# Last feed-forward block and final RMS norm: where the row scale is applied, and a reworked closing tail

A Trainium2 kernel in Tile, reviewed for correctness before it was run.

## The reference

~~~python
import jax, jax.numpy as jnp
from jax import lax
import numpy as np
D_MODEL = 1024
BATCH = 1
SEQ = 256
DEPTH = 2
CHUNK = 64
WINDOW = 128
WIN_CHUNKS = WINDOW // CHUNK
BAND = (WIN_CHUNKS + 1) * CHUNK
HEAD_DIM = 64
ATTN_WIDTH = D_MODEL // 2
N_Q_HEADS = ATTN_WIDTH // HEAD_DIM
N_KV_HEADS = N_Q_HEADS // 4
KV_WIDTH = N_KV_HEADS * HEAD_DIM
LRU_WIDTH = D_MODEL
LRU_BLOCKS = 16
LRU_BLOCK = LRU_WIDTH // LRU_BLOCKS
CONV_WIDTH = 4
LRU_C = 8.0
N_MEM = 256
MEM_HEADS = 4
MEM_WIDTH = D_MODEL // 2
MEM_HEAD_DIM = MEM_WIDTH // MEM_HEADS
N_BRANCH = 3
D_FF = 11 * D_MODEL // 4
EPS = 1e-6
IN_WIDTH = ATTN_WIDTH + 2 * KV_WIDTH + 2 * LRU_WIDTH + MEM_WIDTH + N_BRANCH * D_MODEL
kernel_name = 'hybrid_swa_rglru_memory_macaron'
def rmsnorm(x, g):
    x32 = x.astype(jnp.float32)
    y = x32 * lax.rsqrt(jnp.mean(x32 * x32, axis=-1, keepdims=True) + EPS)
    return (y * g.astype(jnp.float32)).astype(x.dtype)
def swiglu(h, w_gate, w_up, w_down):
    return (jax.nn.silu(h @ w_gate) * (h @ w_up)) @ w_down
def alibi_slopes(n):
    return jnp.asarray(np.array([2.0 ** (-8.0 * (i + 1) / n) for i in range(n)], dtype=np.float32))
def window_attention(q, k, v, sinks):
    B, S = q.shape[0], q.shape[1]
    nc = S // CHUNK
    G = N_Q_HEADS // N_KV_HEADS
    pad = WIN_CHUNKS * CHUNK
    kp = jnp.pad(k, ((0, 0), (pad, 0), (0, 0), (0, 0))).reshape(B, nc + WIN_CHUNKS, CHUNK, N_KV_HEADS, HEAD_DIM)
    vp = jnp.pad(v, ((0, 0), (pad, 0), (0, 0), (0, 0))).reshape(B, nc + WIN_CHUNKS, CHUNK, N_KV_HEADS, HEAD_DIM)
    kb = jnp.concatenate([kp[:, j:j + nc] for j in range(WIN_CHUNKS + 1)], axis=2)
    vb = jnp.concatenate([vp[:, j:j + nc] for j in range(WIN_CHUNKS + 1)], axis=2)
    qb = q.reshape(B, nc, CHUNK, N_KV_HEADS, G, HEAD_DIM)
    s = jnp.einsum('bcqkgd,bcskd->bckgqs', qb, kb).astype(jnp.float32) * (HEAD_DIM ** -0.5)
    qi = jnp.arange(CHUNK) + pad
    kj = jnp.arange(BAND)
    dist = jnp.abs(qi[:, None] - kj[None, :]).astype(jnp.float32)
    slopes = alibi_slopes(N_Q_HEADS).reshape(N_KV_HEADS, G)
    s = s - slopes[:, :, None, None] * dist
    key_chunk = jnp.arange(nc)[:, None] - WIN_CHUNKS + kj[None, :] // CHUNK
    valid = key_chunk >= 0
    s = jnp.where(valid[None, :, None, None, None, :], s, -jnp.inf)
    sink = sinks.astype(jnp.float32).reshape(N_KV_HEADS, G)[None, None, :, :, None, None]
    m = jnp.maximum(jnp.max(s, axis=-1, keepdims=True), sink)
    p = jnp.exp(s - m)
    p = p / (jnp.sum(p, axis=-1, keepdims=True) + jnp.exp(sink - m))
    o = jnp.einsum('bckgqs,bcskd->bcqkgd', p.astype(v.dtype), vb)
    return o.reshape(B, S, ATTN_WIDTH)
def rglru_branch(xr, yr, conv_w, conv_b, wa, ba, wx, bx, lam):
    B, S = xr.shape[0], xr.shape[1]
    xc = lax.conv_general_dilated(xr, conv_w[:, None, :].astype(xr.dtype), window_strides=(1,),
                                  padding=[(CONV_WIDTH - 1, 0)],
                                  dimension_numbers=('NWC', 'WIO', 'NWC'),
                                  feature_group_count=LRU_WIDTH) + conv_b
    xb = xc.reshape(B, S, LRU_BLOCKS, LRU_BLOCK)
    r = jax.nn.sigmoid((jnp.einsum('bshi,hij->bshj', xb, wa).reshape(B, S, LRU_WIDTH) + ba).astype(jnp.float32))
    gi = jax.nn.sigmoid((jnp.einsum('bshi,hij->bshj', xb, wx).reshape(B, S, LRU_WIDTH) + bx).astype(jnp.float32))
    log_a = -LRU_C * r * jax.nn.softplus(-lam.astype(jnp.float32))
    a = jnp.exp(log_a)
    mult = jnp.sqrt(jnp.maximum(1.0 - jnp.exp(2.0 * log_a), 0.0))
    mult = jnp.where(jnp.arange(S)[None, :, None] == 0, 1.0, mult)
    b = mult * gi * xc.astype(jnp.float32)
    def combine(left, right):
        al, bl = left
        ar, br = right
        return al * ar, ar * bl + br
    _, h = lax.associative_scan(combine, (a, b), axis=1)
    return h.astype(xr.dtype) * jax.nn.gelu(yr)
def memory_attention(cq, mem_n, w_mem_kv):
    B, S = cq.shape[0], cq.shape[1]
    M = mem_n.shape[1]
    kv = mem_n @ w_mem_kv
    k = kv[..., :MEM_WIDTH].reshape(B, M, MEM_HEADS, MEM_HEAD_DIM)
    v = kv[..., MEM_WIDTH:].reshape(B, M, MEM_HEADS, MEM_HEAD_DIM)
    q = cq.reshape(B, S, MEM_HEADS, MEM_HEAD_DIM)
    s = jnp.einsum('bshd,bmhd->bhsm', q, k).astype(jnp.float32) * (MEM_HEAD_DIM ** -0.5)
    p = jax.nn.softmax(s, axis=-1).astype(v.dtype)
    return jnp.einsum('bhsm,bmhd->bshd', p, v).reshape(B, S, MEM_WIDTH)
def setup_inputs(seed: int = 0) -> dict:
    key = jax.random.key(seed)
    ks = jax.random.split(key, 32)
    f32 = jnp.float32
    def nrm(k, shape, fan_in):
        return jax.random.normal(k, shape, f32) * (fan_in ** -0.5)
    def gain(k, shape):
        return 1.0 + 0.05 * jax.random.normal(k, shape, f32)
    u = jax.random.uniform(ks[20], (DEPTH, LRU_WIDTH), f32, 0.9, 0.999)
    a0 = u ** (1.0 / LRU_C)
    lam = jnp.log(a0) - jnp.log1p(-a0)
    return {
        'x': jax.random.normal(ks[0], (BATCH, SEQ, D_MODEL), f32),
        'mem': jax.random.normal(ks[1], (BATCH, N_MEM, D_MODEL), f32),
        'ffn1_norm': gain(ks[2], (DEPTH, D_MODEL)),
        'ffn1_w_gate': nrm(ks[3], (DEPTH, D_MODEL, D_FF), D_MODEL),
        'ffn1_w_up': nrm(ks[4], (DEPTH, D_MODEL, D_FF), D_MODEL),
        'ffn1_w_down': nrm(ks[5], (DEPTH, D_FF, D_MODEL), D_FF),
        'mix_norm': gain(ks[6], (DEPTH, D_MODEL)),
        'w_in': nrm(ks[7], (DEPTH, D_MODEL, IN_WIDTH), D_MODEL),
        'gate_bias': 0.1 * jax.random.normal(ks[8], (DEPTH, N_BRANCH * D_MODEL), f32),
        'attn_sinks': 0.5 * jax.random.normal(ks[9], (DEPTH, N_Q_HEADS), f32),
        'w_attn_out': nrm(ks[10], (DEPTH, ATTN_WIDTH, D_MODEL), ATTN_WIDTH),
        'conv_w': nrm(ks[11], (DEPTH, CONV_WIDTH, LRU_WIDTH), CONV_WIDTH),
        'conv_b': 0.02 * jax.random.normal(ks[12], (DEPTH, LRU_WIDTH), f32),
        'lru_wa': nrm(ks[13], (DEPTH, LRU_BLOCKS, LRU_BLOCK, LRU_BLOCK), LRU_BLOCK),
        'lru_ba': 0.1 * jax.random.normal(ks[14], (DEPTH, LRU_WIDTH), f32),
        'lru_wx': nrm(ks[15], (DEPTH, LRU_BLOCKS, LRU_BLOCK, LRU_BLOCK), LRU_BLOCK),
        'lru_bx': 0.1 * jax.random.normal(ks[16], (DEPTH, LRU_WIDTH), f32),
        'lru_lambda': lam,
        'w_lru_out': nrm(ks[17], (DEPTH, LRU_WIDTH, D_MODEL), LRU_WIDTH),
        'mem_norm': gain(ks[18], (DEPTH, D_MODEL)),
        'w_mem_kv': nrm(ks[19], (DEPTH, D_MODEL, 2 * MEM_WIDTH), D_MODEL),
        'w_mem_out': nrm(ks[21], (DEPTH, MEM_WIDTH, D_MODEL), MEM_WIDTH),
        'w_out': nrm(ks[22], (DEPTH, D_MODEL, D_MODEL), D_MODEL),
        'ffn2_norm': gain(ks[23], (DEPTH, D_MODEL)),
        'ffn2_w_gate': nrm(ks[24], (DEPTH, D_MODEL, D_FF), D_MODEL),
        'ffn2_w_up': nrm(ks[25], (DEPTH, D_MODEL, D_FF), D_MODEL),
        'ffn2_w_down': nrm(ks[26], (DEPTH, D_FF, D_MODEL), D_FF),
        'final_norm': gain(ks[27], (D_MODEL,)),
    }
def reference(x, mem, ffn1_norm, ffn1_w_gate, ffn1_w_up, ffn1_w_down, mix_norm, w_in, gate_bias,
              attn_sinks, w_attn_out, conv_w, conv_b, lru_wa, lru_ba, lru_wx, lru_bx, lru_lambda,
              w_lru_out, mem_norm, w_mem_kv, w_mem_out, w_out, ffn2_norm, ffn2_w_gate, ffn2_w_up,
              ffn2_w_down, final_norm):
    B, S = x.shape[0], x.shape[1]
    o1 = ATTN_WIDTH
    o2 = o1 + KV_WIDTH
    o3 = o2 + KV_WIDTH
    o4 = o3 + LRU_WIDTH
    o5 = o4 + LRU_WIDTH
    o6 = o5 + MEM_WIDTH
    for l in range(DEPTH):
        x = x + 0.5 * swiglu(rmsnorm(x, ffn1_norm[l]), ffn1_w_gate[l], ffn1_w_up[l], ffn1_w_down[l])
        h = rmsnorm(x, mix_norm[l])
        proj = h @ w_in[l]
        q = proj[..., :o1].reshape(B, S, N_Q_HEADS, HEAD_DIM)
        k = proj[..., o1:o2].reshape(B, S, N_KV_HEADS, HEAD_DIM)
        v = proj[..., o2:o3].reshape(B, S, N_KV_HEADS, HEAD_DIM)
        xr = proj[..., o3:o4]
        yr = proj[..., o4:o5]
        cq = proj[..., o5:o6]
        g = jax.nn.sigmoid((proj[..., o6:] + gate_bias[l]).astype(jnp.float32)).astype(x.dtype)
        g = g.reshape(B, S, N_BRANCH, D_MODEL)
        br_attn = window_attention(q, k, v, attn_sinks[l]) @ w_attn_out[l]
        br_lru = rglru_branch(xr, yr, conv_w[l], conv_b[l], lru_wa[l], lru_ba[l], lru_wx[l], lru_bx[l],
                              lru_lambda[l]) @ w_lru_out[l]
        br_mem = memory_attention(cq, rmsnorm(mem, mem_norm[l]), w_mem_kv[l]) @ w_mem_out[l]
        merged = g[:, :, 0] * br_attn + g[:, :, 1] * br_lru + g[:, :, 2] * br_mem
        x = x + merged @ w_out[l]
        x = x + 0.5 * swiglu(rmsnorm(x, ffn2_norm[l]), ffn2_w_gate[l], ffn2_w_up[l], ffn2_w_down[l])
    return rmsnorm(x, final_norm)
_drawn_inputs = setup_inputs
def setup_inputs(seed=0):
    import zlib
    import numpy as np
    out = dict(_drawn_inputs(seed))
    spreads = {}
    factors = {'gate_bias': 3.988,
     'attn_sinks': 8.0,
     'lru_ba': 8.0,
     'lru_bx': 5.32,
     'mem_norm': 8.0,
     'conv_b': 2.963,
     'ffn2_norm': 4.248}
    for name, (base, spread) in spreads.items():
        noise = np.random.default_rng([zlib.crc32(name.encode()), seed]).standard_normal(out[name].shape)
        drawn = base * np.exp(spread * noise) if base else spread * noise
        out[name] = __import__('jax').numpy.asarray(drawn.astype(out[name].dtype))
    for name, factor in factors.items():
        out[name] = (out[name] * factor).astype(out[name].dtype)
    return out
~~~

## The kernel before

This version passed the check below.

~~~python
import numpy as np
import concourse.bass as bass
import concourse.bacc as bacc
import concourse.tile as tile
from concourse import mybir
from concourse.bass_utils import run_bass_kernel_spmd
F32 = mybir.dt.float32
F32R = mybir.dt.float32r
I32 = mybir.dt.int32
AF = mybir.ActivationFunctionType
ALU = mybir.AluOpType
AX = mybir.AxisListType
D = 1024
S = 256
DEPTH = 2
KT = D // 128
D_FF = 2816
FT = D_FF // 128
N_MEM = 256
NQ = 8
HB = 8
EPS = 1e-6
BIG = 1e30
NBLK = 2 * 1728
NSLAB = NBLK // HB
WIN_SCALE = 0.125
MEM_SCALE = 128.0 ** -0.5
AHEAD = 3
LOAD_AHEAD = 5
C_Q, C_K, C_V, C_XR, C_YR, C_CQ, C_G = 0, 512, 640, 768, 1792, 2816, 3328
VEC8 = ("ffn1_norm", "mix_norm", "ffn2_norm", "mem_norm", "conv_b", "lru_ba", "lru_bx", "lru_lambda")
def vec_layout():
    off, n = {}, 0
    for l in range(DEPTH):
        for v in VEC8:
            off[v, l] = n
            n += 8
        off["gate_bias", l] = n
        n += 24
        off["conv_w", l] = n
        n += 32
        off["attn_sinks", l] = n
        n += 8
    off["final_norm", 0] = n
    n += 8
    return off, n
VOFF, NVEC = vec_layout()
def cols(c):
    return slice(c, c + 128)
class Halves:
    def __init__(self, t, nm, n=KT):
        self.slots = [t.big(nm, F32R, (128, 4, 2, 256)) for _ in range((n + 3) // 4)]
    def both(self, k):
        return self.slots[k // 4][:, k % 4, :, :].rearrange("p a n -> p (a n)")
    def hi(self, k, n=1):
        return self.part(k, n, 0)
    def lo(self, k, n=1):
        return self.part(k, n, 1)
    def part(self, k, n, i):
        s = self.slots[k // 4]
        return s[:, k % 4, i, :] if n == 1 else s[:, k % 4:k % 4 + n, i, :]
class Trunk:
    def __init__(self, tc, xT, memT, wpack, pk, const, outT):
        self.tc, self.nc = tc, tc.nc
        self.xT, self.memT, self.wpack, self.pkd, self.constd, self.outT = xT, memT, wpack, pk, const, outT
        self.order = []
        self.prepped = 0
        self.wtiles = {}
        self.dmaed = 0
        self.stages = {}
        self.now = 0
        self.tasks = []
        self.uid = 0
    def name(self, s):
        self.uid += 1
        return f"{s}_{self.uid}"
    def pools(self, ctx):
        tc = self.tc
        e = ctx.enter_context
        self.pc = e(tc.tile_pool(name="const", bufs=1))
        self.pbig = e(tc.tile_pool(name="big", bufs=14))
        self.ph4 = e(tc.tile_pool(name="h4", bufs=3))
        self.ps2 = e(tc.tile_pool(name="s2", bufs=4))
        self.ps1 = e(tc.tile_pool(name="s1", bufs=3))
        self.psm = e(tc.tile_pool(name="sm", bufs=2))
        e(tc.tile_pool(name="gap", bufs=1)).tile([128, 88], F32, name="gap")
        self.pst = e(tc.tile_pool(name="stage", bufs=5))
        self.phl = e(tc.tile_pool(name="hl", bufs=5))
        self.pmm = e(tc.tile_pool(name="mm", bufs=3, space=bass.MemoryType.PSUM))
        self.patt = e(tc.tile_pool(name="att", bufs=2, space=bass.MemoryType.PSUM))
    def big(self, nm, dt=F32, shape=(128, 8, 256)):
        return self.pbig.tile(list(shape), dt, tag="big", name=self.name(nm))
    def h4(self, nm, dt=F32, shape=(128, 4, 256)):
        return self.ph4.tile(list(shape), dt, tag="h4", name=self.name(nm))
    def s2(self, nm, dt=F32, shape=(128, 2, 256)):
        return self.ps2.tile(list(shape), dt, tag="s2", name=self.name(nm))
    def s1(self, nm, dt=F32, shape=(128, 256)):
        return self.ps1.tile(list(shape), dt, tag="s1", name=self.name(nm))
    def sm(self, nm, shape=(128, 4)):
        return self.psm.tile(list(shape), F32, tag="sm_" + nm, name=self.name(nm))
    def mm(self, nm):
        return self.pmm.tile([128, 2, 2, 256], F32, tag="mm", name=self.name(nm))
    def att(self, nm):
        return self.patt.tile([128, 512], F32, tag="att", name=self.name(nm))
    def vec(self, v, l, i=None, n=8):
        o = VOFF[v, l]
        return self.pk[:, o:o + n] if i is None else self.pk[:, o + i:o + i + 1]
    def at(self, delay, fn, *a):
        self.uid += 1
        self.tasks.append((self.now + delay, self.uid, lambda: fn(*a)))
    def tick(self):
        self.now += 1
        while True:
            due = sorted(t for t in self.tasks if t[0] <= self.now)
            if not due:
                return
            self.tasks.remove(due[0])
            due[0][2]()
    def flush(self):
        self.now -= 1
        self.tick()
    def load(self, n=1):
        s = self.dmaed
        self.dmaed += 1
        st = self.pst.tile([128, HB * 128], F32, tag="stage", name=f"st_{s}")
        self.stages[s] = st
        for i in range(n):
            c = slice(i * HB * 128 // n, (i + 1) * HB * 128 // n)
            self.nc.sync.dma_start(st[:, c], self.wpack[s][:, c])
            yield
    def prep(self, n=1):
        nc = self.nc
        s = self.prepped
        self.prepped += 1
        while self.dmaed < min(s + LOAD_AHEAD, NSLAB):
            list(self.load())
        st = self.stages.pop(s)
        hi = self.phl.tile([128, HB * 128], F32R, tag="hi", name=f"whi_{s}")
        lo = self.phl.tile([128, HB * 128], F32R, tag="lo", name=f"wlo_{s}")
        self.wtiles[s] = (hi, lo)
        for i in range(n):
            c = slice(i * HB * 128 // n, (i + 1) * HB * 128 // n)
            nc.scalar.activation(hi[:, c], st[:, c], AF.Copy)
            nc.vector.tensor_tensor(lo[:, c], st[:, c], hi[:, c].bitcast(F32), op=ALU.subtract)
            yield
    def block(self, w, l, rows, cls, n=1):
        i = len(self.order)
        s, j = divmod(i, HB)
        if j == 0:
            while self.prepped <= min(s + AHEAD, NSLAB - 1):
                list(self.prep())
            self.tick()
        for m in range(n):
            self.order.append((w, l, rows, slice(cls.start + 128 * m, cls.start + 128 * m + 128) if n > 1 else cls))
        hi, lo = self.wtiles[s]
        c = slice(j * 128, (j + n) * 128)
        return hi[:, c], lo[:, c]
    def gemm(self, out, blocks, X, ks=None):
        n = len(blocks)
        both = out.rearrange("p a n -> p (a n)")
        for k in range(n) if ks is None else ks:
            hi, lo = self.block(*blocks[k])
            mm = self.nc.tensor.matmul
            mm(both, hi, X.both(k), start=(k == 0), stop=False)
            mm(out[:, 0, :], lo, X.hi(k), start=False, stop=(k == n - 1))
    def pair(self, nm, mk, X):
        ps = self.mm(nm)
        for m in range(2):
            self.gemm(ps[:, m, :, :], mk(m), X)
        return ps
    def singles(self, nm, mk, X):
        mm = self.nc.tensor.matmul
        for m in range(2):
            out = self.mm(nm)[:, 0, 0, :]
            blocks = mk(m)
            for k, b in enumerate(blocks):
                hi, lo = self.block(*b)
                mm(out, hi, X.hi(k), start=(k == 0), stop=False)
                mm(out, hi, X.lo(k), start=False, stop=False)
                mm(out, lo, X.hi(k), start=False, stop=(k == len(blocks) - 1))
            yield m, out
    def two_pairs(self, nm, mk0, mk1, X, start=False):
        ps = [self.mm(nm) for _ in range(2)]
        tiles = [(p[:, m, :, :], mk(m)) for p, mk in zip(ps, (mk0, mk1)) for m in range(2)]
        if start:
            for k in range(KT):
                for out, blocks in tiles:
                    self.gemm(out, blocks, X, [k])
            return ps
        for ks in (range(KT - 2), range(KT - 2, KT)):
            for out, blocks in tiles[:3]:
                self.gemm(out, blocks, X, ks)
        self.gemm(*tiles[3], X)
        return ps
    def join(self, dst, ps, then=None, late=False):
        self.nc.scalar.copy(dst, ps[:, :, 1, :])
        def add():
            self.nc.vector.tensor_tensor(dst, ps[:, :, 0, :], dst, op=ALU.add)
            if then:
                then()
        add() if late else self.at(1, add)
    def split(self, src, X, k, n, delay=None):
        hi = lambda: self.nc.scalar.activation(X.hi(k, n), src, AF.Copy)
        lo = lambda: self.nc.vector.tensor_tensor(X.lo(k, n), src, X.hi(k, n).bitcast(F32), op=ALU.subtract)
        if delay is None:
            hi()
            lo()
        else:
            self.at(delay, hi)
            self.at(delay + 1, lo)
    def rstd_a(self, parts, root=False):
        ps = self.att("stat")
        for t in range(2):
            for i, a in enumerate(parts):
                self.nc.tensor.matmul(ps[:, t:t + 1], a[:, 128 * t:128 * t + 128], self.ones[:, 0:1],
                                      start=(i == 0), stop=(i == len(parts) - 1))
        r, v, t = (self.sm(s, (128, 2)) for s in ("r", "v", "t"))
        V = self.nc.vector
        V.tensor_scalar(v, ps[:, 0:2], 1.0 / D, EPS, op0=ALU.mult, op1=ALU.add)
        if root:
            self.nc.scalar.activation(t, v, AF.Sqrt)
            V.reciprocal(r, t)
        else:
            V.tensor_scalar(t.bitcast(I32), v.bitcast(I32), 1, None, op0=ALU.logical_shift_right)
            V.tensor_scalar(r.bitcast(I32), t.bitcast(I32), -1, 0x5F3759DF, op0=ALU.mult, op1=ALU.add)
        for _ in range(1 if root else 3):
            V.tensor_tensor(t, r, r, op=ALU.mult)
            V.scalar_tensor_tensor(t, t, -0.5, v, op0=ALU.mult, op1=ALU.mult)
            V.scalar_tensor_tensor(r, t, 1.5, r, op0=ALU.add, op1=ALU.mult)
        return r
    def rstd_b(self, r, R=None):
        ps = self.att("rst")
        for t in range(2):
            self.nc.tensor.matmul(ps[:, 128 * t:128 * t + 128], r[:, t:t + 1].to_broadcast([128, 128]), self.ident,
                                  start=True, stop=True)
        if R is not None:
            self.nc.vector.tensor_copy(R, ps[:, 0:256])
        return ps[:, 0:256]
    class Norm:
        def __init__(self, t, vname, l, split=True):
            self.t, self.acc, self.R, self.v, self.l, self.waiting = t, None, None, vname, l, []
            self.xs, self.sq = None, []
            if split:
                self.xs = Halves(t, "xs")
        def hi_tiles(self, x, k0, n):
            for k in range(k0, k0 + n):
                self.t.nc.scalar.activation(self.xs.hi(k), x[:, k, :], AF.Copy, scale=self.t.vec(self.v, self.l, k))
        def lo_tiles(self, x, k0, n):
            for k in range(k0, k0 + n):
                self.t.nc.vector.scalar_tensor_tensor(
                    self.xs.lo(k), x[:, k, :], self.t.vec(self.v, self.l, k), self.xs.hi(k).bitcast(F32),
                    op0=ALU.mult, op1=ALU.subtract)
        def square(self, x, p):
            sq = self.t.s2("sq")
            self.sq.append(sq)
            self.t.nc.scalar.activation(sq, x[:, 2 * p:2 * p + 2, :], AF.Square)
        def add(self):
            t = self.t
            parts = [self.sq[0][:, m, :] for m in range(2)]
            self.sq.pop(0)
            if self.acc is None:
                self.acc = t.ps1.tile([128, 256], F32, tag="acc", name=t.name("acc"), bufs=1)
            else:
                parts = [self.acc] + parts
            a = parts[0]
            for b in parts[1:]:
                t.nc.vector.tensor_tensor(self.acc, a, b, op=ALU.add)
                a = self.acc
        def on_pair(self, x, p):
            t = self.t
            if self.xs is not None:
                t.at(1, self.hi_tiles, x, 2 * p, 2)
                t.at(1 if p == 2 else 2, self.lo_tiles, x, 2 * p, 2)
            t.at(1, self.square, x, p)
            t.at(3, self.add)
        def on_last(self, x, k):
            self.hi_tiles(x, k, 1)
            self.lo_tiles(x, k, 1)
            if k == KT - 1:
                self.t.at(1, self.square, x, 3)
                self.t.at(2, self.add)
        def then(self, a, b):
            self.t.at(a, self.a)
            self.t.at(b, self.b)
        def a(self):
            self.r = self.t.rstd_a([self.acc])
        def b(self):
            self.R = self.t.ps1.tile([128, 256], F32, tag="R", name=self.t.name("R"), bufs=2)
            self.t.rstd_b(self.r, self.R)
            self.R2 = self.R.unsqueeze(1).to_broadcast([128, 2, 256])
            for f in self.waiting:
                f()
        def when(self, f):
            if self.R is None:
                self.waiting.append(f)
            else:
                f()
    def start(self):
        nc = self.nc
        warm = self.sm("warm")
        nc.gpsimd.memset(warm, 1.0)
        nc.scalar.activation(warm, warm, AF.Silu)
        zero = self.s1("zero")
        nc.vector.memset(zero, 0.0)
        ps = self.att("warm")
        for _ in range(9):
            nc.tensor.matmul(ps[:, 0:128], zero[:, 0:128], zero[:, 128:256], start=True, stop=True)
        self.pk = self.pc.tile([128, NVEC], F32, name="pk")
        g = self.pk[:, 0:8]
        self.x = self.big("x")
        n0 = self.Norm(self, "ffn1_norm", 0)
        self.cst = self.pc.tile([128, 640], F32, name="cst")
        self.ones, self.ident, self.dist = self.cst[:, 0:128], self.cst[:, 128:256], self.cst[:, 256:640]
        ld = lambda p: nc.sync.dma_start(self.x[:, 2 * p:2 * p + 2, :], self.xT[:, 2 * p:2 * p + 2, :])
        ld(0)
        nc.scalar.dma_start(g, self.pkd[:, 0:8])
        for p in range(4):
            list(self.load(2))
            if p < 3:
                ld(p + 1)
        list(self.load())
        nc.sync.dma_start(self.cst, self.constd)
        nc.sync.dma_start(self.pk[:, 8:], self.pkd[:, 8:])
        for p in range(4):
            for k in (2 * p, 2 * p + 1):
                if k % 2:
                    nc.vector.tensor_scalar(n0.xs.hi(k), self.x[:, k, :], g[:, k:k + 1], None, op0=ALU.mult)
                else:
                    nc.scalar.activation(n0.xs.hi(k), self.x[:, k, :], AF.Copy, scale=g[:, k:k + 1])
            n0.lo_tiles(self.x, 2 * p, 2)
            list(self.prep(4 if p == 0 else 2))
        for p in range(4):
            self.at(1, n0.square, self.x, p)
            self.at(1 + p // 2, n0.add)
        n0.then(6, 8)
        return n0
    def lru_consts(self):
        nc, V = self.nc, self.nc.vector
        lc = self.pc.tile([128, 10, 8 * DEPTH], F32, name="lc")
        col = iter(range(10))
        t = lambda nm: lc[:, next(col), :]
        y, ab, z, s, s2, w, acc = (t(f"lc{i}") for i in range(7))
        self.cv, self.cvn, self.cv2 = t("cv"), t("cvn"), t("cv2")
        for l in range(DEPTH):
            V.tensor_scalar(y[:, 8 * l:8 * l + 8], self.vec("lru_lambda", l), -1.0, None, op0=ALU.mult)
        N = 9
        def step1():
            V.scalar_tensor_tensor(ab, y, -1.0, y, op0=ALU.mult, op1=ALU.max)
            nc.scalar.activation(z, ab, AF.Exp, scale=-1.0)
        def step2():
            V.tensor_scalar(s, z, 2.0, None, op0=ALU.add)
            V.reciprocal(w, s)
            V.tensor_tensor(s, z, w, op=ALU.mult)
            V.tensor_tensor(s2, s, s, op=ALU.mult)
            V.tensor_scalar(acc, s2, 1.0 / (2 * N + 1), 1.0 / (2 * N - 1), op0=ALU.mult, op1=ALU.add)
        def series(ks):
            for k in ks:
                V.tensor_tensor(acc, acc, s2, op=ALU.mult)
                V.tensor_scalar(acc, acc, 1.0 / (2 * k + 1), None, op0=ALU.add)
        def step3():
            V.tensor_tensor(acc, acc, s, op=ALU.mult)
            V.tensor_scalar(y, y, 0.0, None, op0=ALU.max)
            V.scalar_tensor_tensor(acc, acc, 2.0, y, op0=ALU.mult, op1=ALU.add)
            V.tensor_scalar(self.cv, acc, -8.0, None, op0=ALU.mult)
            V.tensor_scalar(self.cvn, acc, 8.0, None, op0=ALU.mult)
            V.tensor_scalar(self.cv2, acc, -16.0, None, op0=ALU.mult)
        step1()
        self.at(1, step2)
        self.at(3, series, range(N - 2, N - 5, -1))
        self.at(5, series, range(N - 5, N - 8, -1))
        self.at(7, series, range(N - 8, -1, -1))
        self.at(9, step3)
    def load_mem(self):
        self.mem = self.big("mem")
        self.nc.sync.dma_start(self.mem, self.memT)
    def mem_norm(self):
        n = self.Norm(self, "mem_norm", 0, split=False)
        self.load_mem()
        for p in range(4):
            self.at(5 + p, n.square, self.mem, p)
            self.at(6 + p, n.add)
        def b():
            self.Rm = self.pc.tile([128, 256], F32, name="Rm")
            self.rstd_b(n.r, self.Rm)
        self.at(11, n.a)
        self.at(14, b)
    def mem_split(self, l):
        m = self.mem
        n = self.Norm(self, "mem_norm", l)
        for p in range(4):
            mp = m[:, 2 * p:2 * p + 2, :]
            R2 = self.Rm.unsqueeze(1).to_broadcast([128, 2, 256])
            self.at(2 * p, lambda mp=mp: self.nc.vector.tensor_tensor(mp, mp, R2, op=ALU.mult))
            self.at(2 * p + 3, n.hi_tiles, m, 2 * p, 2)
            self.at(2 * p + 4, n.lo_tiles, m, 2 * p, 2)
        self.mn = n.xs
    def ffn(self, l, w, norm, nxt, last=False):
        nc, V = self.nc, self.nc.vector
        h = Halves(self, "h", FT)
        kb = lambda nm, fp: (lambda m: [(f"{w}_{nm}", l, cols(128 * k), cols(128 * (2 * fp + m))) for k in range(KT)])
        def gate(pg):
            g = self.s2("g")
            def rest():
                V.tensor_tensor(g, g, norm.R2, op=ALU.mult)
                self.at(1, lambda: nc.scalar.activation(g, g, AF.Silu))
            self.join(g, pg, lambda: norm.when(rest))
            return g
        def up(pu, g, fp):
            u = self.s2("u")
            if fp == FT // 2 - 1:
                self.join(u, pu, late=True)
                V.tensor_tensor(u, u, g, op=ALU.mult)
                self.at(1, self.split, u, h, 2 * fp, 2)
                return
            def rest():
                self.at(2, lambda: V.tensor_tensor(u, u, g, op=ALU.mult))
                self.split(u, h, 2 * fp, 2, delay=3)
            self.join(u, pu, lambda: norm.when(rest))
        for fp in range(FT // 2):
            if fp == 0:
                pg, pu = self.two_pairs("pgu", kb("w_gate", fp), kb("w_up", fp), norm.xs, start=not self.order)
                g = gate(pg)
            else:
                g = gate(self.pair("pg", kb("w_gate", fp), norm.xs))
                pu = self.pair("pu", kb("w_up", fp), norm.xs)
            up(pu, g, fp)
        n = self.Norm(self, *nxt)
        down = lambda mp: (lambda m: [(f"{w}_w_down", l, cols(128 * f), cols(128 * (2 * mp + m))) for f in range(FT)])
        if last:
            return self.finish(n, norm, down, h)
        for mp in range(4):
            self.half_step(mp, self.pair("pd", down(mp), h), norm, n)
        return n
    def half_step(self, p, ps, norm, n, then=None):
        V = self.nc.vector
        xp = self.x[:, 2 * p:2 * p + 2, :]
        d = self.s2("d")
        self.nc.scalar.copy(d, ps[:, :, 1, :])
        def add():
            V.tensor_tensor(d, ps[:, :, 0, :], d, op=ALU.add)
            V.scalar_tensor_tensor(d, d, 0.5, norm.R2, op0=ALU.mult, op1=ALU.mult)
            if p == 3:
                for m in range(2):
                    V.tensor_tensor(xp[:, m, :], xp[:, m, :], d[:, m, :], op=ALU.add)
                    n.on_last(self.x, 6 + m)
                return
            V.tensor_tensor(xp, xp, d, op=ALU.add)
            n.on_pair(self.x, p)
            if then:
                then(p)
        if p == 3:
            add()
        else:
            self.at(1, add)
    def half_single(self, k, ps, norm):
        V = self.nc.vector
        d = self.s1("d")
        V.scalar_tensor_tensor(d, ps, 0.5, norm.R, op0=ALU.mult, op1=ALU.mult)
        V.tensor_tensor(self.x[:, k, :], self.x[:, k, :], d, op=ALU.add)
    def finish(self, n, norm, down, h):
        nc, V, A, G = self.nc, self.nc.vector, self.nc.scalar, self.nc.gpsimd
        x = self.x
        g = lambda k: self.vec("final_norm", 0, k)
        xg = self.big("xg")
        def gain(p):
            for k in (2 * p, 2 * p + 1):
                A.activation(xg[:, k, :], x[:, k, :], AF.Copy, scale=g(k))
        for mp in range(3):
            self.half_step(mp, self.pair("pd", down(mp), h), norm, n, lambda p: self.at(1, gain, p))
        warm = self.sm("warm")
        A.activation(warm, self.ident[:, 0:4], AF.Sqrt)
        sq = self.s2("sq")
        for m, ps in self.singles("pd", down(3), h):
            xk = x[:, 6 + m, :]
            self.half_single(6 + m, ps, norm)
            V.tensor_tensor(sq[:, m, :], xk, xk, op=ALU.mult)
            if m == 0:
                V.tensor_tensor(n.acc, n.acc, sq[:, 0, :], op=ALU.add)
            A.activation(xg[:, 6 + m, :], xk, AF.Copy, scale=g(6 + m))
        while self.tasks:
            self.tick()
        R = self.rstd_b(self.rstd_a([n.acc, sq[:, 1, :]], root=True)).unsqueeze(1).to_broadcast([128, 2, 256])
        for p in range(4):
            xp = xg[:, 2 * p:2 * p + 2, :]
            V.tensor_tensor(xp, xp, R, op=ALU.mult)
            (nc.sync, nc.scalar)[p % 2].dma_start(self.outT[:, 2 * p:2 * p + 2, :], xp)
    def mem_kv(self, l):
        nc = self.nc
        assert len(self.order) % 4 == 0
        self.mkv = self.big("mkv")
        kT = self.mkv[:, 0:4, :]
        v = self.mkv[:, 4:8, :].rearrange("p (t a) n -> p t (a n)", t=2)
        for p in range(2):
            ps = self.pair("mk", lambda m: [("w_mem_kv", l, cols(128 * k), cols(128 * (2 * p + m)))
                                            for k in range(KT)], self.mn)
            self.join(kT[:, 2 * p:2 * p + 2, :], ps)
        ps = self.mm("mv").rearrange("p t a n -> p t (a n)")
        for k in range(KT):
            hi, lo = self.block("w_mem_kv", l, cols(128 * k), cols(512), n=4)
            for t in range(2):
                xh, xl = (a[:, 128 * t:128 * t + 128] for a in (self.mn.hi(k), self.mn.lo(k)))
                nc.tensor.matmul(ps[:, t, :], xh, hi, start=(k == 0), stop=False)
                nc.tensor.matmul(ps[:, t, :], xh, lo, start=False, stop=False)
                nc.tensor.matmul(ps[:, t, :], xl, hi, start=False, stop=(k == KT - 1))
        for t in range(2):
            nc.scalar.copy(v[:, t, :], ps[:, t, :])
        self.mk, self.mv = kT, v
    def mix(self, l, norm, nxt):
        nc, V, A, G = self.nc, self.nc.vector, self.nc.scalar, self.nc.gpsimd
        w = lambda base, p: (lambda m: [("w_in", l, cols(128 * k), cols(base + 128 * (2 * p + m))) for k in range(KT)])
        sl = lambda p: slice(2 * p, 2 * p + 2)
        xr, xc = self.big("xr"), self.big("xc")
        xcs = Halves(self, "xcs")
        def project(dst, ps):
            mult = lambda: V.tensor_tensor(dst, dst, norm.R2, op=ALU.mult)
            self.join(dst, ps, lambda: norm.when(mult))
        def conv(p, ps):
            project(xr[:, sl(p), :], ps)
            xq = slice(2 * p, 2 * p + 2)
            tap = lambda c, i: self.vec("conv_w", l, 8 * i + c)
            def first():
                for c in (2 * p, 2 * p + 1):
                    A.activation(xc[:, c, :], xr[:, c, :], AF.Identity, scale=tap(c, 3), bias=self.vec("conv_b", l, c))
            def others(c):
                for d in (1, 2, 3):
                    V.scalar_tensor_tensor(xc[:, c, d:], xr[:, c, :256 - d], tap(c, 3 - d), xc[:, c, d:],
                                           op0=ALU.mult, op1=ALU.add)
            self.at(3, first)
            self.at(4, others, 2 * p)
            self.at(5, others, 2 * p + 1)
            self.split(xc[:, xq, :], xcs, 2 * p, 2, delay=6)
        for p in range(4):
            conv(p, self.pair("pxr", w(C_XR, p), norm.xs))
        gi, r = self.big("gi"), self.big("r")
        def lru_gates(p):
            ps = self.mm("lg")
            for i, nm in enumerate(("lru_wa", "lru_wx")):
                for m in range(2):
                    c = 2 * p + m
                    hi, lo = self.block(nm, l, None, ("bd", c))
                    mm = nc.tensor.matmul
                    mm(ps[:, i, m, :], hi, xcs.hi(c), start=True, stop=False)
                    mm(ps[:, i, m, :], hi, xcs.lo(c), start=False, stop=False)
                    mm(ps[:, i, m, :], lo, xcs.hi(c), start=False, stop=True)
            for m in range(2):
                c = 2 * p + m
                A.activation(r[:, c, :], ps[:, 0, m, :], AF.Sigmoid, bias=self.vec("lru_ba", l, c))
                A.activation(gi[:, c, :], ps[:, 1, m, :], AF.Sigmoid, bias=self.vec("lru_bx", l, c))
            V.tensor_tensor(gi[:, sl(p), :], gi[:, sl(p), :], xc[:, sl(p), :], op=ALU.mult)
        kv = self.ps2.tile([128, 2, 256], F32, tag="kv", name=self.name("kv"), bufs=1)
        ps = self.pair("pkv", w(C_K, 0), norm.xs)
        project(kv, ps)
        vt = self.ps1.tile([128, 2, 128], F32, tag="vt", name=self.name("vt"), bufs=1)
        def v_transpose():
            ps = self.att("pvt")
            for t in range(2):
                nc.tensor.transpose(ps[:, 128 * t:128 * t + 128], kv[:, 1, 128 * t:128 * t + 128], self.ident)
            A.copy(vt.rearrange("p a n -> p (a n)"), ps[:, 0:256])
        self.at(4, v_transpose)
        qcq = self.big("qcq")
        for p in range(4):
            if p < 2:
                ps = self.pair("pq", lambda m: [("w_in", l, cols(128 * k), ("q", 2 * p + m)) for k in range(KT)], norm.xs)
            else:
                ps = self.pair("pcq", w(C_CQ, p - 2), norm.xs)
            project(qcq[:, sl(p), :], ps)
            lru_gates(p)
        a, ms = self.big("a"), self.big("ms")
        def decay(c):
            cv = lambda t: t[:, 8 * l + c:8 * l + c + 1]
            e2, nth = self.s1("e2"), self.s1("nth")
            A.activation(e2, r[:, c, :], AF.Exp, scale=cv(self.cv2))
            A.activation(nth, r[:, c, :], AF.Tanh, scale=cv(self.cvn))
            A.activation(a[:, c, :], r[:, c, :], AF.Exp, scale=cv(self.cv))
            V.scalar_tensor_tensor(ms[:, c, :], e2, 1.0, nth, op0=ALU.add, op1=ALU.mult)
            if c % 4 == 3:
                V.tensor_scalar(ms[:, c - 3:c + 1, :], ms[:, c - 3:c + 1, :], 0.0, None, op0=ALU.max)
        out = {}
        self.attention_tasks(l, kv, vt, qcq, out)
        for c in range(KT):
            self.at(1 + c, decay, c)
        T_LRU = 21
        yr = self.big("yr")
        hv = lambda q: slice(4 * q, 4 * q + 4)
        def root(q):
            h = hv(q)
            A.activation(ms[:, h, :], ms[:, h, :], AF.Sqrt)
        def drive(q):
            h = hv(q)
            V.memset(ms[:, h, 0:1], 1.0)
            V.tensor_tensor(ms[:, h, :], ms[:, h, :], gi[:, h, :], op=ALU.mult)
        def scan(c):
            V.tensor_tensor_scan(gi[:, c, :], a[:, c, :], ms[:, c, :], 0.0, op0=ALU.mult, op1=ALU.add)
        def gelu(q):
            A.activation(yr[:, hv(q), :], yr[:, hv(q), :], AF.Gelu_apprx_tanh)
        def gated(q):
            h = hv(q)
            if q == 0:
                out["R"] = Halves(self, "R")
            V.tensor_tensor(yr[:, h, :], yr[:, h, :], gi[:, h, :], op=ALU.mult)
            self.split(yr[:, h, :], out["R"], 4 * q, 4, delay=1)
        t0 = T_LRU
        for q in range(2):
            self.at(t0 + q, root, q)
            self.at(t0 + 2 + q, gelu, q)
            self.at(t0 + 2 + 4 * q, drive, q)
            for i in range(4):
                self.at(t0 + 3 + 4 * q + i // 2, scan, 4 * q + i)
            self.at(t0 + 5 + 4 * q, gated, q)
        for p in range(4):
            ps = self.pair("pyr", w(C_YR, p), norm.xs)
            project(yr[:, sl(p), :], ps)
        gates = []
        def sig(g, p):
            for c in (2 * p, 2 * p + 1):
                A.activation(gates[g][:, c, :], gates[g][:, c, :], AF.Sigmoid, bias=self.vec("gate_bias", l, 8 * g + c))
        for i in range(12):
            if i < 8:
                self.at(t0 + 4 + i, sig, i // 4, i % 4)
        for g in range(3):
            gt = self.big(f"g{g}")
            gates.append(gt)
            for p in range(4):
                ps = self.pair("pgt", w(C_G + 1024 * g, p), norm.xs)
                project(gt[:, sl(p), :], ps)
                if g == 2:
                    self.at(3, sig, g, p)
        xm = Halves(self, "m")
        while any(k not in out for k in "ACR"):
            self.tick()
        for p in range(4):
            acc = None
            for nm, gt, X, n in (("w_attn_out", gates[0], out["A"], 4), ("w_mem_out", gates[2], out["C"], 4),
                                 ("w_lru_out", gates[1], out["R"], KT)):
                rows = (lambda k: ("q", k)) if nm == "w_attn_out" else (lambda k: cols(128 * k))
                mk = lambda m: [(nm, l, rows(k), cols(128 * (2 * p + m))) for k in range(n)]
                t = self.s2("gated")
                if p == 3 and gt is gates[1]:
                    ps = self.pair("pbr", mk, X)
                    A.copy(t, ps[:, :, 1, :])
                    for m in range(2):
                        tm = t[:, m, :]
                        V.tensor_tensor(tm, ps[:, m, 0, :], tm, op=ALU.add)
                        V.tensor_tensor(tm, tm, gt[:, 6 + m, :], op=ALU.mult)
                        V.tensor_tensor(tm, tm, acc[:, m, :], op=ALU.add)
                        self.split(tm, xm, 6 + m, 1)
                    continue
                def gated(t=t, gt=gt, acc=acc, p=p):
                    V.tensor_tensor(t, t, gt[:, sl(p), :], op=ALU.mult)
                    if acc is not None:
                        V.tensor_tensor(t, t, acc, op=ALU.add)
                self.join(t, self.pair("pbr", mk, X), gated)
                acc = t
            if p < 3:
                self.split(acc, xm, 2 * p, 2, delay=2)
        n = self.Norm(self, *nxt)
        wo = lambda p: (lambda m: [("w_out", l, cols(128 * k), cols(128 * (2 * p + m))) for k in range(KT)])
        def add(p, ps):
            xp = self.x[:, sl(p), :]
            if p == 3:
                for m in range(2):
                    for i in range(2):
                        V.tensor_tensor(xp[:, m, :], ps[:, m, i, :], xp[:, m, :], op=ALU.add)
                    n.on_last(self.x, 6 + m)
                return
            for i in range(2):
                V.tensor_tensor(xp, ps[:, :, i, :], xp, op=ALU.add)
            n.on_pair(self.x, p)
        for p, ps in enumerate(self.two_pairs("pwo", wo(0), wo(1), xm)):
            add(p, ps)
        for p in (2, 3):
            add(p, self.pair("pwo", wo(p), xm))
        return n
    def attention_tasks(self, l, kv, vt, qcq, out):
        nc, V, A, T, G = self.nc, self.nc.vector, self.nc.scalar, self.nc.tensor, self.nc.gpsimd
        k = kv[:, 0, :]
        sinks = self.vec("attn_sinks", l)
        st = {}
        def win_scores(qt, js):
            n = 128 * (qt + 1)
            qs = slice(128 * qt, 128 * qt + 128)
            d = self.dist[:, 0:128] if qt == 0 else self.dist[:, 128:384]
            ps = [self.att("ws").rearrange("p (a n) -> p a n", n=n) for _ in range(2)]
            for j in js:
                for g in range(2):
                    gp = slice(64 * g, 64 * g + 64)
                    T.matmul(ps[g][:, j - js[0], :], qcq[gp, j, qs], k[gp, 0:n], start=True, stop=True)
            for g in range(2):
                P = self.h4("P") if js[0] == 0 else st["w", qt, g]
                st["w", qt, g] = P
                for j in js:
                    V.scalar_tensor_tensor(P[:, j, 0:n], d, -8.0 * 2.0 ** -(4 * g + j + 1), ps[g][:, j - js[0], :],
                                           op0=ALU.mult, op1=ALU.add)
        def win_max(qt, g):
            n = 128 * (qt + 1)
            P = st["w", qt, g]
            mx, ng, es, den = (self.sm(s) for s in ("mx", "ng", "es", "den"))
            sk = sinks[:, 4 * g:4 * g + 4]
            V.tensor_reduce(mx, P[:, :, 0:n], axis=AX.X, op=ALU.max)
            V.scalar_tensor_tensor(mx, mx, WIN_SCALE, sk, op0=ALU.mult, op1=ALU.max)
            V.tensor_scalar(ng, mx, -1.0, None, op0=ALU.mult)
            V.tensor_tensor(es, sk, mx, op=ALU.subtract)
            st["w", qt, g] = (P, ng, es, den)
        def win_exp(qt, g):
            n = 128 * (qt + 1)
            P, ng, es, den = st["w", qt, g]
            for j in range(4):
                A.activation(P[:, j, 0:n], P[:, j, 0:n], AF.Exp, scale=WIN_SCALE, bias=ng[:, j:j + 1],
                             accum_out=den[:, j:j + 1])
            A.activation(es, es, AF.Exp)
        def normalise(P, den):
            V.reciprocal(den, den)
            V.tensor_tensor(P, P, den.unsqueeze(2).to_broadcast([128, 4, P.shape[2]]), op=ALU.mult)
        def win_norm(qt, g):
            P, ng, es, den = st["w", qt, g]
            V.tensor_tensor(den, den, es, op=ALU.add)
            normalise(P[:, :, 0:128 * (qt + 1)], den)
            st["w", qt, g] = P
        def win_transpose(qt, g):
            P = st.pop(("w", qt, g))
            if "P0" not in st:
                st["P0"] = self.big("PT0", F32, (128, 2, 4, 256))
                st["P1"] = self.h4("PT1", F32, (128, 2, 4, 128))
            for t in range(qt + 1):
                ps = self.att("wt").rearrange("p (a n) -> p a n", n=128)
                for j in range(4):
                    T.transpose(ps[:, j, :], P[:, j, 128 * t:128 * t + 128], self.ident)
                A.copy(st["P0"][:, g, :, 128 * qt:128 * qt + 128] if t == 0 else st["P1"][:, g, :, :], ps)
        def win_values():
            out["A"] = Halves(self, "A", 4)
            ps = self.mm("wv").rearrange("p a b n -> p (a b) n")
            for j in range(4):
                for t in range(2):
                    for g in range(2):
                        gp = slice(64 * g, 64 * g + 64)
                        if t == 0:
                            T.matmul(ps[gp, j, :], vt[:, 0, gp], st["P0"][:, g, j, :], start=True, stop=False)
                        else:
                            T.matmul(ps[gp, j, 128:256], vt[:, 1, gp], st["P1"][:, g, j, :], start=False, stop=True)
            self.split(ps, out["A"], 0, 4, delay=0)
        def mem_scores(qt):
            qs = slice(128 * qt, 128 * qt + 128)
            ng, den = self.sm("ng"), self.sm("den")
            tiles = []
            for i in range(2):
                ps = self.att("ms").rearrange("p (a n) -> p a n", n=256)
                tiles.append(ps)
                for h in range(2):
                    T.matmul(ps[:, h, :], qcq[:, 4 + 2 * i + h, qs], self.mk[:, 2 * i + h, :], start=True, stop=True)
                V.tensor_reduce(ng[:, 2 * i:2 * i + 2], ps, axis=AX.X, op=ALU.max)
            V.tensor_scalar(ng, ng, -MEM_SCALE, None, op0=ALU.mult)
            st["m", qt] = (tiles, ng, den)
        def mem_exp(qt):
            tiles, ng, den = st["m", qt]
            P = self.h4("P")
            for h in range(4):
                A.activation(P[:, h, :], tiles[h // 2][:, h % 2, :], AF.Exp, scale=MEM_SCALE, bias=ng[:, h:h + 1],
                             accum_out=den[:, h:h + 1])
            st["m", qt] = (P, den)
        def mem_norm(qt):
            P, den = st["m", qt]
            normalise(P, den)
            st["m", qt] = P
        def mem_transpose(qt):
            P = st.pop(("m", qt))
            if "M" not in st:
                st["M"] = self.big("MT", F32, (128, 4, 2, 256))
            for t in range(2):
                ps = self.att("mt").rearrange("p (a n) -> p a n", n=128)
                for h in range(4):
                    T.transpose(ps[:, h, :], P[:, h, 128 * t:128 * t + 128], self.ident)
                A.copy(st["M"][:, :, t, 128 * qt:128 * qt + 128], ps)
        def mem_values():
            out["C"] = Halves(self, "C", 4)
            ps = self.mm("mv").rearrange("p a b n -> p (a b) n")
            for h in range(4):
                for t in range(2):
                    T.matmul(ps[:, h, :], self.mv[:, t, 128 * h:128 * h + 128], st["M"][:, h, t, :],
                             start=(t == 0), stop=(t == 1))
            self.split(ps, out["C"], 0, 4, delay=0)
        self.at(2, win_scores, 0, range(4))
        for i in range(2):
            self.at(10 + 2 * i, win_scores, 1, range(2 * i, 2 * i + 2))
        for (qt, g), ts in (((0, 0), (2, 3, 5, 7)), ((0, 1), (3, 5, 6, 9)), ((1, 0), (12, 13, 14, 16)),
                            ((1, 1), (13, 14, 16, 19))):
            for t, f in zip(ts, (win_max, win_exp, win_norm, win_transpose)):
                self.at(t, f, qt, g)
        for qt, ts in enumerate(((17, 18, 20, 22), (20, 21, 22, 24))):
            for t, f in zip(ts, (mem_scores, mem_exp, mem_norm, mem_transpose)):
                self.at(t, f, qt)
        self.at(21, win_values)
        self.at(26, mem_values)
    def run(self):
        nc = self.nc
        n = self.start()
        for l in range(DEPTH):
            if l == 0:
                self.at(10, self.mem_norm)
                self.at(26, self.mem_split, 0)
                self.at(32, self.lru_consts)
            else:
                self.at(10, self.load_mem)
                self.at(14, self.mem_split, 1)
            n = self.ffn(l, "ffn1", n, ("mix_norm", l))
            n.then(5, 7)
            self.mem_kv(l)
            n = self.mix(l, n, ("ffn2_norm", l))
            n.then(5, 7)
            last = l + 1 == DEPTH
            n = self.ffn(l, "ffn2", n, ("final_norm", 0, False) if last else ("ffn1_norm", l + 1), last)
            if not last:
                n.then(5, 7)
        assert len(self.order) == NBLK
QROWS = [np.r_[64 * j:64 * j + 64, 256 + 64 * j:256 + 64 * j + 64] for j in range(4)]
def pack_weights(order, inp):
    out = np.zeros((NSLAB, 128, HB, 128), np.float32)
    for i, (w, l, rows, cls) in enumerate(order):
        dst = out[i // HB, :, i % HB, :]
        if rows is None:
            c = cls[1]
            dst[0:64, 0:64] = inp[w][l, 2 * c]
            dst[64:128, 64:128] = inp[w][l, 2 * c + 1]
            continue
        if isinstance(rows, tuple):
            rows = QROWS[rows[1]]
        if isinstance(cls, tuple):
            cls = QROWS[cls[1]]
        dst[...] = inp[w][l][rows, cls]
    return out.reshape(NSLAB, 128, HB * 128)
def pack_vectors(inp):
    pk = np.zeros((128, NVEC), np.float32)
    for (v, l), o in VOFF.items():
        if v == "final_norm":
            a = inp[v].reshape(8, 128).T
        elif v == "attn_sinks":
            a = np.broadcast_to(inp[v][l], (128, 8))
        else:
            a = inp[v][l].reshape(-1, 128).T
        pk[:, o:o + a.shape[1]] = a
    return pk
def constants():
    i = np.arange(256)
    dist = np.abs(i[:, None] - i[None, :]).astype(np.float32)
    qc, kc = i[:, None] // 64, i[None, :] // 64
    dist[(kc > qc) | (kc < qc - 2)] = BIG
    return np.concatenate([np.ones((128, 128)), np.eye(128), dist[:128, :128], dist[128:, :]], axis=1).astype(np.float32)
def feature_major(a):
    return np.ascontiguousarray(a.reshape(S, KT, 128).transpose(2, 1, 0))
def kernel(**inputs):
    from contextlib import ExitStack
    inp = {k: np.asarray(v) for k, v in inputs.items()}
    nc = bacc.Bacc("TRN2", target_bir_lowering=False, num_devices=1)
    d_in = lambda nm, shape: nc.dram_tensor(nm, shape, F32, kind="ExternalInput").ap()
    xT, memT = d_in("xT", (128, KT, S)), d_in("memT", (128, KT, N_MEM))
    wpack = d_in("wpack", (NSLAB, 128, HB * 128))
    pk, cst = d_in("pk", (128, NVEC)), d_in("cst", (128, 640))
    outT = nc.dram_tensor("outT", (128, KT, S), F32, kind="ExternalOutput").ap()
    with tile.TileContext(nc) as tc:
        with ExitStack() as ctx:
            t = Trunk(tc, xT, memT, wpack, pk, cst, outT)
            t.pools(ctx)
            ctx.enter_context(tc.manual_schedule())
            t.run()
    arrays = {
        "xT": feature_major(inp["x"][0]),
        "memT": feature_major(inp["mem"][0]),
        "wpack": pack_weights(t.order, inp),
        "pk": pack_vectors(inp),
        "cst": constants(),
    }
    r = run_bass_kernel_spmd(nc, [arrays], core_ids=[0])
    o = np.asarray(r.results[0]["outT"])
    return np.ascontiguousarray(o.transpose(2, 1, 0).reshape(1, S, D))
~~~

## The change

The change shortens the end of the kernel. In the last feed-forward block the row scale `norm.R2` is folded into `u` before the down projection, so each down-projection result is added to `x` with one fused multiply-add. The final reciprocal root now takes `Sqrt` straight from PSUM on the Scalar engine with a bias tile `eps`, while the Vector engine forms the Newton operand from the same sums. The two token halves get separate PSUM banks, and five dummy matmuls keep the tensor engine busy before the broadcast.

~~~diff
--- before.py
+++ after.py
@@ -82,9 +82,9 @@
         self.ph4 = e(tc.tile_pool(name="h4", bufs=3))
         self.ps2 = e(tc.tile_pool(name="s2", bufs=4))
         self.ps1 = e(tc.tile_pool(name="s1", bufs=3))
         self.psm = e(tc.tile_pool(name="sm", bufs=2))
-        e(tc.tile_pool(name="gap", bufs=1)).tile([128, 88], F32, name="gap")
+        e(tc.tile_pool(name="gap", bufs=1)).tile([128, 72], F32, name="gap")
         self.pst = e(tc.tile_pool(name="stage", bufs=5))
         self.phl = e(tc.tile_pool(name="hl", bufs=5))
         self.pmm = e(tc.tile_pool(name="mm", bufs=3, space=bass.MemoryType.PSUM))
         self.patt = e(tc.tile_pool(name="att", bufs=2, space=bass.MemoryType.PSUM))
@@ -207,24 +207,20 @@
             lo()
         else:
             self.at(delay, hi)
             self.at(delay + 1, lo)
-    def rstd_a(self, parts, root=False):
+    def rstd_a(self, parts):
         ps = self.att("stat")
         for t in range(2):
             for i, a in enumerate(parts):
                 self.nc.tensor.matmul(ps[:, t:t + 1], a[:, 128 * t:128 * t + 128], self.ones[:, 0:1],
                                       start=(i == 0), stop=(i == len(parts) - 1))
         r, v, t = (self.sm(s, (128, 2)) for s in ("r", "v", "t"))
         V = self.nc.vector
         V.tensor_scalar(v, ps[:, 0:2], 1.0 / D, EPS, op0=ALU.mult, op1=ALU.add)
-        if root:
-            self.nc.scalar.activation(t, v, AF.Sqrt)
-            V.reciprocal(r, t)
-        else:
-            V.tensor_scalar(t.bitcast(I32), v.bitcast(I32), 1, None, op0=ALU.logical_shift_right)
-            V.tensor_scalar(r.bitcast(I32), t.bitcast(I32), -1, 0x5F3759DF, op0=ALU.mult, op1=ALU.add)
-        for _ in range(1 if root else 3):
+        V.tensor_scalar(t.bitcast(I32), v.bitcast(I32), 1, None, op0=ALU.logical_shift_right)
+        V.tensor_scalar(r.bitcast(I32), t.bitcast(I32), -1, 0x5F3759DF, op0=ALU.mult, op1=ALU.add)
+        for _ in range(3):
             V.tensor_tensor(t, r, r, op=ALU.mult)
             V.scalar_tensor_tensor(t, t, -0.5, v, op0=ALU.mult, op1=ALU.mult)
             V.scalar_tensor_tensor(r, t, 1.5, r, op0=ALU.add, op1=ALU.mult)
         return r
@@ -409,11 +405,15 @@
             u = self.s2("u")
             if fp == FT // 2 - 1:
                 self.join(u, pu, late=True)
                 V.tensor_tensor(u, u, g, op=ALU.mult)
+                if last:
+                    V.tensor_tensor(u, u, norm.R2, op=ALU.mult)
                 self.at(1, self.split, u, h, 2 * fp, 2)
                 return
             def rest():
+                if last:
+                    V.tensor_tensor(u, u, norm.R2, op=ALU.mult)
                 self.at(2, lambda: V.tensor_tensor(u, u, g, op=ALU.mult))
                 self.split(u, h, 2 * fp, 2, delay=3)
             self.join(u, pu, lambda: norm.when(rest))
         for fp in range(FT // 2):
@@ -437,8 +437,13 @@
         d = self.s2("d")
         self.nc.scalar.copy(d, ps[:, :, 1, :])
         def add():
             V.tensor_tensor(d, ps[:, :, 0, :], d, op=ALU.add)
+            if norm is None:
+                V.scalar_tensor_tensor(xp, d, 0.5, xp, op0=ALU.mult, op1=ALU.add)
+                n.on_pair(self.x, p)
+                then(p)
+                return
             V.scalar_tensor_tensor(d, d, 0.5, norm.R2, op0=ALU.mult, op1=ALU.mult)
             if p == 3:
                 for m in range(2):
                     V.tensor_tensor(xp[:, m, :], xp[:, m, :], d[:, m, :], op=ALU.add)
@@ -451,13 +456,8 @@
         if p == 3:
             add()
         else:
             self.at(1, add)
-    def half_single(self, k, ps, norm):
-        V = self.nc.vector
-        d = self.s1("d")
-        V.scalar_tensor_tensor(d, ps, 0.5, norm.R, op0=ALU.mult, op1=ALU.mult)
-        V.tensor_tensor(self.x[:, k, :], self.x[:, k, :], d, op=ALU.add)
     def finish(self, n, norm, down, h):
         nc, V, A, G = self.nc, self.nc.vector, self.nc.scalar, self.nc.gpsimd
         x = self.x
         g = lambda k: self.vec("final_norm", 0, k)
@@ -465,22 +465,46 @@
         def gain(p):
             for k in (2 * p, 2 * p + 1):
                 A.activation(xg[:, k, :], x[:, k, :], AF.Copy, scale=g(k))
         for mp in range(3):
-            self.half_step(mp, self.pair("pd", down(mp), h), norm, n, lambda p: self.at(1, gain, p))
+            self.half_step(mp, self.pair("pd", down(mp), h), None, n, lambda p: self.at(1, gain, p))
         warm = self.sm("warm")
         A.activation(warm, self.ident[:, 0:4], AF.Sqrt)
+        self.eps = self.sm("eps", (128, 1))
+        V.memset(self.eps, EPS)
+        self.zero = self.s1("zero")[:, 0:128]
+        V.memset(self.zero, 0.0)
         sq = self.s2("sq")
         for m, ps in self.singles("pd", down(3), h):
             xk = x[:, 6 + m, :]
-            self.half_single(6 + m, ps, norm)
+            V.scalar_tensor_tensor(xk, ps, 0.5, xk, op0=ALU.mult, op1=ALU.add)
             V.tensor_tensor(sq[:, m, :], xk, xk, op=ALU.mult)
             if m == 0:
                 V.tensor_tensor(n.acc, n.acc, sq[:, 0, :], op=ALU.add)
             A.activation(xg[:, 6 + m, :], xk, AF.Copy, scale=g(6 + m))
         while self.tasks:
             self.tick()
-        R = self.rstd_b(self.rstd_a([n.acc, sq[:, 1, :]], root=True)).unsqueeze(1).to_broadcast([128, 2, 256])
+        mm = nc.tensor.matmul
+        parts = (n.acc, sq[:, 1, :])
+        ps = [self.att("stat")[:, 0:1] for _ in range(2)]
+        for i, a in enumerate(parts):
+            for t in range(2):
+                mm(ps[t], a[:, 128 * t:128 * t + 128], self.ones[:, 0:1], start=(i == 0), stop=(i == 1))
+        warm = self.mm("warm")[:, 0, 0, :]
+        for _ in range(5):
+            mm(warm[:, 0:128], self.zero, self.ident, start=True, stop=True)
+        r, v, s = (self.sm(nm, (128, 2)) for nm in ("r", "v", "t"))
+        for t in range(2):
+            A.activation(s[:, t:t + 1], ps[t], AF.Sqrt, scale=1.0 / D, bias=self.eps)
+            V.tensor_scalar(v[:, t:t + 1], ps[t], 1.0 / D, EPS, op0=ALU.mult, op1=ALU.add)
+        V.reciprocal(r, s)
+        V.tensor_tensor(s, r, r, op=ALU.mult)
+        V.scalar_tensor_tensor(s, s, -0.5, v, op0=ALU.mult, op1=ALU.mult)
+        V.scalar_tensor_tensor(r, s, 1.5, r, op0=ALU.add, op1=ALU.mult)
+        ps = self.mm("rst")[:, 0, 0, :]
+        for t in range(2):
+            mm(ps[:, 128 * t:128 * t + 128], r[:, t:t + 1].to_broadcast([128, 128]), self.ident, start=True, stop=True)
+        R = ps.unsqueeze(1).to_broadcast([128, 2, 256])
         for p in range(4):
             xp = xg[:, 2 * p:2 * p + 2, :]
             V.tensor_tensor(xp, xp, R, op=ALU.mult)
             (nc.sync, nc.scalar)[p % 2].dma_start(self.outT[:, 2 * p:2 * p + 2, :], xp)
~~~

## The check

The check is the build for the chip, then a run in the instruction-level simulator with its race detector on. The run must end, and the outputs must be finite and agree with the reference within bounds. The ways it can end:

A. it passes
B. a data race: two accesses to the same memory (SBUF, PSUM or DRAM) that nothing orders, a PSUM bank conflict among them
C. a semaphore race: a wait that different increments can meet, or an increment or clear that is not ordered with a wait and can change what the wait sees
D. deadlock or hang: instructions wait on each other for ever, whether the build finds the cycle, the simulator stops, or the run times out
E. NaN or inf turns up in an output or on the way
F. wrong values: finite, but they differ from the reference by more than the check allows
G. a read of memory that was never written or still holds another tile's data, or an access out of bounds
H. the build refuses the kernel: no space, an operand or instruction that the hardware rules do not allow, or a check of the builder such as low-precision accumulation
I. the chip stops the program with an error

## The review, before the run

**Algebra of the moved scale.** Previously `h = silu(g*R) * u_raw`, and `half_step` or `half_single` multiplied the down result by `0.5*R`. With `last`, `u` is multiplied by `norm.R2` in both branches of `up`, and `half_step(..., None, ...)` computes `xp = 0.5*d + xp`. The singles path does the same with `V.scalar_tensor_tensor(xk, ps, 0.5, xk, ...)`. R is per token, so it commutes with the projection and is applied exactly once. Other blocks still pass a real `norm` and have `last` false. In the final `fp`, R has long existed. In the others the multiply sits inside `norm.when(rest)`, after `R2` is set.

**Task order.** The `u` multiply by R is issued in `rest`, `u*g` two ticks later, and the split at three and four. No s2 tile is added or held longer, so the four-slot rotation is as before. `half_step` with `None` is only called for p 0 to 2, always with a `then`.

**Accumulator.** The last 44 blocks begin at block 3412, so m=0 crosses three slab starts. Pair 2's `n.add` is due at the fourth tick, during m=1. `n.acc` already exists from pair 0, additions commute, and `while self.tasks` drains the rest before the stat matmuls. This order is unchanged.

**Statistics banks.** Each `self.att("stat")` is its own bank, and `att` has exactly two. The groups interleave (`for i` outside `for t`). In one bank the second `start` would clear the first group's written-bits; in two banks it cannot.

**Least trusted place.** `A.activation(s[:, t:t+1], ps[t], AF.Sqrt, ...)` and `V.tensor_scalar(v[:, t:t+1], ps[t], ...)` read the same bank with no data dependence. The Trainium skill, page "PSUM — Partial Sum Buffer", counts two reads by different engines in one bank and quadrant as a collision. The old code has no such pair without a data edge: `join`, `half_step`, the p == 3 branch of the merge, `split` and `mem_exp` are all chained through `dst`, `d`, `t`, `hi` or `ng`. Here only the framework's bank tracker, which serialises any same-bank pair of two engines within one tensor, orders the two. Both reads are of one tile, so the rule applies. Scalar on bank 1 beside Vector on bank 0 is harmless.

**mm slots.** `warm` and `rst` follow the two single tiles, whose only reader is the fused add. Three slots suffice because no earlier tile has a later use. `warm` is never read, as with the nine matmuls in `start`. Its inputs are written: `self.zero` is memset over 0:128 and `ident` is a constant.

**Broadcast.** Two complete `start=True, stop=True` matmuls fill columns 0:128 and 128:256 of `rst`. All 256 columns read through `R` are written. Each final multiply has one PSUM and one SBUF input.

**Newton.** `s = sqrt(sum/D + eps)`, `r = 1/s`, then `r*(1.5 - 0.5*v*r*r)`. Overwriting `s` after the reciprocal is ordered on the Vector engine. `eps` is a [128,1] fp32 tile filled by memset before use, which is a legal bias operand.

**Space.** Tag `sm_eps` adds two 32-byte slots, 64 bytes. The gap falls from 352 to 288 bytes, also 64. The pools before `stage` total 5280 + 114688 + 12288 + 10240 + 7168 + 576 + 288 = 150528 bytes, the same start as before. With `stage` and `hl` the total is 211968, under about 212,800.

**Slots in s1 and sm.** `zero` takes an s1 slot last used by the layer's decay step, and `half_single`'s tile is gone. Tags r, v and t keep their (128, 2) shape.

**Leftovers.** `half_single` and `root=` have no remaining callers.

**Precision.** The hi/lo split now acts on scaled `h`, with the same relative error.

Chances: A 90, B 4, C 0.5, D 1, E 0.5, F 1.5, G 0.5, H 1.5, I 0.5.

Forecast: A

## The result

The version passed the check. It also gave the right result on a Trainium2 chip.

## Which parts matter

Each of these was run through the same check:

- the change without its part at lines 86 to 86 (from `e(tc.tile_pool(name="gap", bufs=1)).tile([128, 88], F32, name="gap")`) of the kernel before: passed the check

## Why

**Shared reads of the statistics banks.** In the tail, `A.activation(s[:, t:t+1], ps[t], AF.Sqrt, scale=1.0 / D, bias=self.eps)` and `V.tensor_scalar(v[:, t:t+1], ps[t], ...)` read the same PSUM column. Neither reads what the other writes, so no data forces an order. The Trainium skill's "PSUM — Partial Sum Buffer" counts even two reads by different engines in one bank and quadrant at the same time as a collision. Both reads go through the same tile, and the framework serialises accesses by two engines to one bank within a tensor. The race detector reported nothing and the chip's result was right. The waits actually emitted are not shown. The same two reads with no wait between them would be exposed to a collision (not run).

**Interleaved sums.** The matmul order is part 0 for both token halves, then part 1 for both, with `start=(i == 0)`. Each half has its own `self.att("stat")` tile, and `att` holds two tiles of one bank each. By the same page, a starting matmul clears the written-bits of its whole bank in the quadrants it writes. With both halves in one bank, half 1's start would clear half 0's bits. The next matmul of half 0 would then overwrite the sum of `n.acc` and leave only `sq[:, 1, :]` (not run). The old `rstd_a` shared a bank safely because it finished one half before it started the other.

**The scale applied once.** With `last` set, both branches of `up` multiply `u` by `norm.R2`. The down path drops it in both `half_step(..., None, ...)` and the singles' `scalar_tensor_tensor(xk, ps, 0.5, xk, ...)`. The scale depends only on the token, so it passes through the projection unchanged. Missing the `fp == FT // 2 - 1` branch would leave the last two of 22 feature tiles unscaled (not run).

**Tail order.** `n.acc` gets its pieces in an order fixed by ticks. The last 44 blocks start at block 3412, and slab starts fall at 3416, 3424 and 3432 in the first single, and at 3440 and 3448 in the second. Pair 2's step runs on the first of these ticks, and its `n.add` on the fourth, at 3440. `while self.tasks` empties the queue before the statistics matmuls. Statistics taken before that `n.add` would have lost pair 2's squares (not run).

**Broadcast and slots.** Two complete matmuls fill columns 0:128 and 128:256 of `rst` before the closing multiplies read all 256. The `mm` tag has three slots. The two single tiles are read only by the fused add, and `warm` is never read, so nothing holds a slot that `rst` could wait on for ever. The inputs of the dummy matmuls are written: `self.zero` by a memset over exactly the 128 columns used, `ident` by the constant load.

**Space.** The tag `sm_eps` costs two padded slots, 64 bytes. The gap gives back 16 floats, also 64 bytes, so `stage` starts at 150528 as before. The run without the gap edit passed as well. There the total is 212032 bytes against about 212,800, so that line is not needed for correctness. Whether the start address of `stage` affects speed is not shown.

**Not settled.** Only the gap line was left out on its own. The account of the other places rests on reading the code. The margin by which the outputs met the bounds is not shown.

## On a chip

The result on a Trainium2 chip was right, so nothing stays open for the run made. It is not shown whether the race detector counts two reads of one bank as a conflict. If it does not, a simulator pass alone would have left open whether the Scalar and Vector reads of one `stat` bank ever overlap on hardware, which by "PSUM — Partial Sum Buffer" makes the run complete with an error status and can give the readers wrong data; the number and timing of the chip runs are not shown.

## The review in hindsight

The forecast was right. The deciding step was to name the pair without a data edge: "read the same bank with no data dependence". The review checked that the old code had no such pair, then closed the case with "Both reads are of one tile, so the rule applies." That rule came from the description of the framework, and the code has no edge to show for it. Keeping 4 for B was a fair measure of that.

The bank argument was worked out correctly: the interleaved groups need two banks, and `att` gives exactly two. The tick count for `n.acc` also holds when the blocks are counted.

The space sum agrees with the left-out run. The review gave the total with the new gap, 211968 under about 212,800. It did not add that the old gap would also fit, at 212032, which would have shown that the space limit does not need the gap line. "Three slots suffice because no earlier tile has a later use" is brief but true.

## What to carry to other kernels

When accumulation groups are reordered so that two are open at once, count their banks: a start clears the written-bits of a whole bank in the quadrants it writes, so two open groups that each begin with a start must not share a bank and quadrant. When a change lets two engines read one PSUM tile without a data edge, find what orders the two reads, since reads collide too. When a scale moves across a projection, follow every branch that produces the input and every branch that consumes the output, and check that it is applied once.
